# A change to a kernel

A Trainium2 kernel in raw Bass. Each change is traced through the code before it is run; then its result is given, and at the end why.

## The inputs

From the reference program:

~~~python
D_MODEL = 1024
BATCH = 1
SEQ = 256
DEPTH = 2
CHUNK = 64
N_A = DEPTH // 2
N_B = DEPTH - N_A
N_DENSE = (DEPTH + 1) // 2
N_MOE = DEPTH // 2
RET_HEADS = 8
RET_DK = D_MODEL // RET_HEADS
RET_DV = 2 * D_MODEL // RET_HEADS
RET_IN = 2 * RET_HEADS * RET_DK + 2 * RET_HEADS * RET_DV
ROPE_BASE = 10000.0
SB_HEADS = 16
SB_DH = D_MODEL // SB_HEADS
Q_BLOCK = 128
FF_DENSE = 2816
N_EXPERTS = 8
TOP_K = 2
FF_EXPERT = 3584
EPS = 1e-6
kernel_name = "yoco_retention_stickbreaking_moe_adaln"
_drawn_inputs = setup_inputs
def setup_inputs(seed: int = 0) -> dict:
    key = jax.random.key(seed)
    ks = jax.random.split(key, 24)
    D = D_MODEL
    def nrm(k, shape, fan_in, s=1.0):
        return jax.random.normal(k, shape, jnp.float32) * (s * fan_in ** -0.5)
    def gain(k, shape):
        return 1.0 + 0.02 * jax.random.normal(k, shape, jnp.float32)
    x = jax.random.normal(ks[0], (BATCH, SEQ, D), jnp.float32)
    c = jax.random.normal(ks[1], (BATCH, D), jnp.float32)
    offset = jax.random.randint(ks[2], (BATCH, 1), 0, 4096, dtype=jnp.int32)
    positions = offset + jnp.arange(SEQ, dtype=jnp.int32)[None, :]
    return {
        "x": x,
        "c": c,
        "positions": positions,
        "ada_w": nrm(ks[3], (DEPTH, D, 6 * D), D, 0.5),
        "ada_b": 0.02 * jax.random.normal(ks[4], (DEPTH, 6 * D), jnp.float32),
        "norm_mix": gain(ks[5], (DEPTH, D)),
        "norm_ff": gain(ks[6], (DEPTH, D)),
        "ret_w_in": nrm(ks[7], (N_A, D, RET_IN), D),
        "ret_gn": gain(ks[8], (N_A, RET_HEADS * RET_DV)),
        "ret_w_out": nrm(ks[9], (N_A, RET_HEADS * RET_DV, D), RET_HEADS * RET_DV),
        "kv_ada_w": nrm(ks[10], (D, 2 * D), D, 0.5),
        "kv_ada_b": 0.02 * jax.random.normal(ks[11], (2 * D,), jnp.float32),
        "kv_norm": gain(ks[12], (D,)),
        "kv_w": nrm(ks[13], (D, 2 * SB_HEADS * SB_DH), D),
        "sb_w_q": nrm(ks[14], (N_B, D, SB_HEADS * SB_DH), D),
        "sb_w_out": nrm(ks[15], (N_B, SB_HEADS * SB_DH, D), SB_HEADS * SB_DH),
        "ff_w_in": nrm(ks[16], (N_DENSE, D, 2 * FF_DENSE), D),
        "ff_w_out": nrm(ks[17], (N_DENSE, FF_DENSE, D), FF_DENSE),
        "moe_router": nrm(ks[18], (N_MOE, D, N_EXPERTS), D),
        "moe_w_in": nrm(ks[19], (N_MOE, N_EXPERTS, D, 2 * FF_EXPERT), D),
        "moe_w_out": nrm(ks[20], (N_MOE, N_EXPERTS, FF_EXPERT, D), FF_EXPERT),
        "final_norm": gain(ks[21], (D,)),
    }
def setup_inputs(seed=0):
    import zlib
    import numpy as np
    out = dict(_drawn_inputs(seed))
    spreads = {}
    factors = {'norm_mix': 5.543,
     'norm_ff': 4.844,
     'ret_gn': 8.0,
     'kv_ada_b': 6.269,
     'kv_norm': 25.569,
     'final_norm': 7.467}
    for name, (base, spread) in spreads.items():
        noise = np.random.default_rng([zlib.crc32(name.encode()), seed]).standard_normal(out[name].shape)
        drawn = base * np.exp(spread * noise) if base else spread * noise
        out[name] = __import__('jax').numpy.asarray(drawn.astype(out[name].dtype))
    for name, factor in factors.items():
        out[name] = (out[name] * factor).astype(out[name].dtype)
    return out
~~~

## The kernel

This version passes the check below. Parts that the changes do not touch are left out, as marked.

~~~python
from contextlib import ExitStack
import numpy as np
import concourse.bass as bass
from concourse import mybir
P = 128
S = 256
D = 1024
NB = S // P
KC = D // P
TW = 512
RET_HEADS, DK, DV, CHUNK = 8, 128, 256, 64
PAIRS = RET_HEADS // 2
SB_HEADS, DH = 16, 64
# ... lines 14 to 19 left out
RAW, RING = 6, 3
DMA_SCRATCH = 2048
PAIR_STEPS = 5
HALF = 2048
# ... lines 24 to 27 left out
U_SBO = U_KV + 12
# ... lines 29 to 32 left out
SH, SC, G = 0, 8, 16
MIX0, FF0, KVM, MIX1, FF1 = 0, 24, 48, 64, 88
V_MIX, V_FF, V_KVN, V_GN, V_C = 112, 128, 144, 152, 168
def trunk(nc, x_d, c_d, pos_d, ada_w, ada_b, norm_mix, norm_ff, ret_w_in, ret_gn, ret_w_out, kv_ada_w,
# ... lines 37 to 42 left out
    with ctx:
# ... lines 44 to 48 left out
        w_hi = sb("w_hi", [P, RING, HALF], f32r)
        w_lo = sb("w_lo", [P, RING, HALF], f32r)
        x = sb("x", [P, NB, D])
        hT_hi = sb("hT_hi", [P, KC, S], f32r)
        hT_lo = sb("hT_lo", [P, KC, S], f32r)
# ... lines 54 to 61 left out
        before = sb("before", [P, P])
        after = sb("after", [P, P])
# ... lines 64 to 66 left out
        modc = sb("modc", [P, 112])
        cond = sb("cond", [P, KC])
        scol = sb("scol", [P, 5, KC])
# ... lines 70 to 78 left out
        ps = ctx.enter_context(nc.psum_tensor("ps", [P, 8, 512], f32))
# ... lines 80 to 110 left out
        def h32_at(q, b):
            return (h32_0 if q == 0 else h32)[:, b, :, :]
# ... lines 113 to 139 left out
        hk_hi = hT_hi[:, :, :].rearrange("p c s -> p (c s)").rearrange("p (b d) -> p b d", b=NB)
        hk_lo = hT_lo[:, :, :].rearrange("p c s -> p (c s)").rearrange("p (b d) -> p b d", b=NB)
# ... lines 142 to 183 left out
        xT_done = sem("xT_done"); h32a_ok = sem("h32a_ok"); h32b_ok = sem("h32b_ok"); h_hi_ok = sem("h_hi_ok"); h_ok = sem("h_ok")
# ... lines 185 to 384 left out
        def _(pool):
# ... lines 386 to 398 left out
            def diagonal(g, dg, col, tiles):
                pool.wait_ge(mod_ok, tiles)
                pool.tensor_tensor(dg, ident[:, :].unsqueeze(1).to_broadcast([P, KC, P]),
                                   modc[:, col:col + KC].unsqueeze(2).to_broadcast([P, KC, P]),
                                   ALU.mult).then_inc(diag_ok, 1)
            def rope(i):
# ... lines 405 to 417 left out
                pool.tensor_tensor(o2, ta, tb, ALU.add).then_inc(roped, 1)
# ... lines 419 to 438 left out
        def _(pe):
            def passes(out, a_hi, a_lo, b_hi, b_lo, first, last):
                pe.matmul(out, a_hi, b_hi, start=first, stop=False)
                pe.matmul(out, a_hi, b_lo, start=False, stop=False)
                return pe.matmul(out, a_lo, b_hi, start=False, stop=last)
            def landed(c, m, q):
                pe.wait_ge(lo_done, before_half(c, m) + (q + 1))
            def by_rows(c, m, a_hi, a_lo, kc0, blocks, bank0, first, last_one):
                s = c % RING
                for t in range(2):
                    landed(c, m, t)
                    for b in range(blocks):
                        tok = slice(b * P, (b + 1) * P)
                        for n in range(2):
                            cols = slice(t * D + n * TW, t * D + (n + 1) * TW)
                            last = passes(ps[:, bank0 + 2 * b + n, :], a_hi[:, kc0 + t, tok], a_lo[:, kc0 + t, tok],
                                          w_hi[:, s, cols], w_lo[:, s, cols], first and t == 0, last_one and t == 1)
                    last.then_inc(w_used, 1)
            def block_rows(c, a_hi, a_lo, kc0, b, bank0, first, last_one):
                s, tok = c % RING, slice(b * P, (b + 1) * P)
                for t in range(2):
                    if b == 0:
                        landed(c, 0, t)
                    for n in range(2):
                        cols = slice(t * D + n * TW, t * D + (n + 1) * TW)
                        last = passes(ps[:, bank0 + n, :], a_hi[:, kc0 + t, tok], a_lo[:, kc0 + t, tok],
                                      w_hi[:, s, cols], w_lo[:, s, cols], first and t == 0, last_one and t == 1)
# ... lines 466 to 473 left out
            def transpose_x(n, b):
                pe.wait_ge(xn_ok, NB * n + b + 1)
                for c in range(KC):
                    last = pe.transpose(ps[:, 2 * b + c // 4, (c % 4) * P:(c % 4 + 1) * P],
                                        (xn0 if n == 0 else xn)[:, b, c * P:(c + 1) * P], ident[:, :])
                    if c % 4 == 3:
                        last.then_inc(xT_done, 1)
            def turn_over(bank, times):
                for _ in range(times):
                    pe.transpose(ps[:, bank, 0:P], ident[:, :], ident[:, :])
            def run_up(bank, a, b, times):
                for _ in range(times):
                    pe.matmul(ps[:, bank, :], a, b, start=True, stop=True)
            def broadcast_gate(g, dg, bank, parts=range(2)):
                pe.wait_ge(diag_ok, g + 1)
                for n in parts:
                    last = pe.matmul(ps[:, bank + n, :], ones[:, :],
                                     dg[:, 4 * n:4 * n + 4, :].rearrange("p c q -> p (c q)"), start=True, stop=True)
                if 1 in parts:
                    last.then_inc(gbc_done, 1)
            pe.wait_ge(const_ok, 1)
            pe.wait_ge(small_in, 8 * 16)
            pe.transpose(ps[:, 4, 0:P], rows[:, 0, :], ident[:, :])
            pe.transpose(ps[:, 4, P:P + 48], rows[0:48, 1, :], ident[0:48, 0:48]).then_inc(vecT_done, 1)
            reduce_ada(0, 6)
            transpose_x(0, 0)
            transpose_x(0, 1)
            pe.wait_ge(cond_ok, 1)
            pe.wait_ge(first_in, 32)
            for c in range(4):
                for kc in range(KC):
                    cols = slice(kc % 4 * TW + c * P, kc % 4 * TW + (c + 1) * P)
                    last = pe.matmul(ps[:, 5, c:c + 1], ada_first[:, kc // 4, cols], cond[:, kc:kc + 1],
                                     start=kc == 0, stop=kc == KC - 1)
            last.then_inc(first_done, 1)
            reduce_ada(1, 7)
            pe.wait_ge(mod_ok, 1)
            reduce_ada(2, 6)
            pe.wait_ge(hi_done, 1)
            run_up(4, w_hi[:, 0, 0:P], w_hi[:, 0, 0:TW], 12)
            def transpose_r(i):
                pe.wait_ge(r_ok, i + 1)
                for c in range(4):
                    for b in range(NB):
                        last = pe.transpose(ps[:, 6 + c // 2, (c % 2) * S + b * P:(c % 2) * S + (b + 1) * P],
                                            gs[:, b, c * P:(c + 1) * P], ident[:, :])
                last.then_inc(outT_done, 1)
            def tile(c, m, banks):
                for h in range(2):
                    s = (c + h) % RING
                    for t in range(4):
                        if t % 2 == 0:
                            landed(c + h, m, t // 2)
                        kc = 4 * h + t
                        cols = slice(t * TW, (t + 1) * TW)
                        for b, bank in enumerate(banks):
                            tok = slice(b * P, (b + 1) * P)
                            last = passes(ps[:, bank, :], hT_hi[:, kc, tok], hT_lo[:, kc, tok],
                                          w_hi[:, s, cols], w_lo[:, s, cols], kc == 0, kc == KC - 1)
# ... lines 533 to 548 stand in the diff
                        block_half(c, h, b, bank, q)
            def mix(i):
                pe.wait_ge(pt_ok, i + 1)
                pe.wait_ge(v_ev, i + 1)
                for hd in range(2):
                    vc = slice(hd * DV, (hd + 1) * DV)
                    pe.matmul(ps[:, 4, vc], PT[:, hd, 0:P], v_t[:, 0, vc], start=True, stop=True)
                    pe.matmul(ps[:, 5, vc], PT[:, hd, P:S], v_t[:, 0, vc], start=True, stop=False)
                    last = pe.matmul(ps[:, 5, vc], PT[:, hd, S:384], v_t[:, 1, vc], start=False, stop=True)
                last.then_inc(pv_done, 1)
            def pair_of_heads(i, m):
                later = not isinstance(i, int)
                if later:
                    pe.wait_ge(qk_ev, i)
                    pe.wait_ge(mod_ok, 2 * i + 1)
                if later:
                    tile(0, m, (0, 1))
                else:
                    tile_by_blocks(0, (0, 1), 0)
                if later:
                    pe.wait_ge(mod_ok, 2 * i + 2)
                    mix(i - 1)
                    pe.wait_ge(qk_ev, i + 1)
                    reduce_ada(4, 0, m - 1)
                    pe.wait_ge(gs_ok, i)
                tile(2, m, (2, 3))
                if later:
                    transpose_r(i - 1)
                pe.wait_ge(roped, i + 1)
                for g in range(4):
                    for b in range(NB):
                        last = pe.transpose(ps[:, 4 + g // 2, (g % 2) * S + b * P:(g % 2) * S + (b + 1) * P],
                                            qkr[:, b, g * P:(g + 1) * P], ident[:, :])
                last.then_inc(qkT_done, 1)
                pe.wait_ge(v_ev, i + 1)
                tile(4, m, (2, 3))
                pe.wait_ge(qkT_ev, i + 1)
                reduce_ada(3, 4, m)
                if later:
                    pe.wait_ge(r32_ok, i)
                else:
                    pe.wait_ge(mod_ok, 3)
                for hd in range(2):
                    pe.matmul(ps[:, 6 + hd, 0:S], qkT[:, 2 + hd, 0:P], qkT[:, hd, :], start=True, stop=True)
                    last = pe.matmul(ps[:, 6 + hd, S:384], qkT[:, 2 + hd, P:S], qkT[:, hd, P:S], start=True, stop=True)
                last.then_inc(sc_done, 1)
            pair_of_heads(0, 0)
            with pe.Fori(0, PAIRS - 1) as k:
                pair_of_heads(k + 1, k + 1)
            pe.wait_ge(v_ev, PAIRS)
            for b in range(NB):
                if b == 1:
                    pe.wait_ge(gs_ok, PAIRS)
                block_rows(U_OUT, rT_hi, rT_lo, 0, b, 2 * b, True, False)
            for m in range(1, 5):
# ... lines 604 to 670 left out
            def columns(c, first, end, bank0, q, a_hi, a_lo):
                for n in range(first, end):
                    cn, s = c + n // 2, (c + n // 2) % RING
                    pe.wait_ge(h_ok, 4 * q + 3 + n // 2)
                    landed(cn, 0, n % 2)
                    for t in (2 * (n % 2), 2 * (n % 2) + 1):
                        kc = 4 * (n // 2) + t
                        for k in range(4):
                            wc = slice(t * TW + k * P, t * TW + (k + 1) * P)
                            o = ps[:, bank0 + k // 2, (k % 2) * S:(k % 2 + 1) * S]
                            pe.matmul(o, w_hi[:, s, wc], a_hi[:, kc, :], start=kc == 0 and k % 2 == 0, stop=False,
                                      skip_group_check=True)
                            pe.matmul(o, w_hi[:, s, wc], a_lo[:, kc, :], start=False, stop=False,
                                      skip_group_check=True)
                            last = pe.matmul(o, w_lo[:, s, wc], a_hi[:, kc, :], start=False, stop=kc == KC - 1,
                                             skip_group_check=True)
                    last.then_inc(w_used, 1)
            def token_rows(c, n, bank0, step, a_hi, a_lo, kc0, first, last_one):
                landed(c, 0, n)
                for t in (2 * n, 2 * n + 1):
                    cols = slice(t * TW, (t + 1) * TW)
                    for b in range(NB):
                        tok = slice(b * P, (b + 1) * P)
                        last = passes(ps[:, bank0 + step * b, :], a_hi[:, kc0 + t, tok], a_lo[:, kc0 + t, tok],
                                      w_hi[:, c % RING, cols], w_lo[:, c % RING, cols], first and t == 0,
                                      last_one and t == 3)
                last.then_inc(w_used, 1)
            def values(n):
                token_rows(U_KV + 10 + n // 2, n % 2, 4, 1, hT_hi, hT_lo, 4 * (n // 2), n < 2, n >= 2)
            def out_rows(h, t, n):
                token_rows(U_SBO + 2 * h + t, n, 4 - 4 * t, 1, oT_hi, oT_lo, 4 * h, h == 0, h == 1)
            def out_block(b, t):
                c, tok = U_SBO + 2 + t, slice(b * P, (b + 1) * P)
                for kc in range(4):
                    if b == 0 and kc % 2 == 0:
                        landed(c, 0, kc // 2)
                    cols = slice(kc * TW, (kc + 1) * TW)
                    last = passes(ps[:, 4 - 4 * t + b, :], oT_hi[:, 4 + kc, tok], oT_lo[:, 4 + kc, tok],
                                  w_hi[:, c % RING, cols], w_lo[:, c % RING, cols], False, kc == 3)
# ... lines 710 to 718 left out
            def scores(c):
# ... lines 720 to 724 left out
                for h in range(2):
                    r = slice(DH * h, DH * (h + 1))
# ... lines 727 to 739 left out
            def mix_values(c):
# ... lines 741 to 747 left out
                for h in range(2):
                    o = ps[DH * h:DH * (h + 1), 6 + c % 2, :]
                    vc = slice((2 * c + h) * DH, (2 * c + h + 1) * DH)
# ... lines 751 to 759 left out
            columns(U_KV + 2, 0, 4, 6, 2, hT_hi, hT_lo)
# ... lines 761 to 763 left out
            columns(U_KV + 6, 0, 1, 6, 2, hT_hi, hT_lo)
            scores(0)
            reduce_last(24)
            columns(U_KV + 6, 1, 2, 6, 2, hT_hi, hT_lo)
            scores(1)
            columns(U_KV + 6, 2, 3, 6, 2, hT_hi, hT_lo)
            tails(0)
            columns(U_KV + 6, 3, 4, 6, 2, hT_hi, hT_lo)
# ... lines 772 to 816 left out
            first_w = w_hi[:, U_MOE % RING, 0:TW]
# ... lines 818 to 856 left out
            def up_first(c, m, ne):
                for h in range(2):
                    s = (c + h) % RING
                    pe.wait_ge(hgh_ok, 2 * ne + h + 1)
                    for t in range(4):
                        if t % 2 == 0:
                            landed(c + h, m, t // 2)
                        kc, cols = 4 * h + t, slice(t * TW, (t + 1) * TW)
                        pe.matmul(ps[:, 0, :], hg_hi[:, kc, :], w_hi[:, s, cols], start=kc == 0, stop=False)
                        pe.matmul(ps[:, 0, :], hg_hi[:, kc, :], w_lo[:, s, cols], start=False, stop=False)
                    pe.wait_ge(hgl_ok, 2 * ne + h + 1)
                    for t in range(4):
                        kc, cols = 4 * h + t, slice(t * TW, (t + 1) * TW)
                        last = pe.matmul(ps[:, 0, :], hg_lo[:, kc, :], w_hi[:, s, cols], start=False, stop=kc == KC - 1)
                        if t % 2:
                            last.then_inc(w_used, 1)
            def up(c, m, bank):
                for h in range(2):
                    s = (c + h) % RING
                    for t in range(4):
                        if t % 2 == 0:
                            landed(c + h, m, t // 2)
                        kc, cols = 4 * h + t, slice(t * TW, (t + 1) * TW)
                        last = passes(ps[:, bank, :], hg_hi[:, kc, :], hg_lo[:, kc, :], w_hi[:, s, cols],
                                      w_lo[:, s, cols], kc == 0, kc == KC - 1)
                        if t % 2:
                            last.then_inc(w_used, 1)
            def up_few(c, m, bank):
                for h in range(2):
                    s = (c + h) % RING
                    for t in range(4):
                        if t % 2 == 0:
                            landed(c + h, m, t // 2)
                        kc, cols = 4 * h + t, slice(t * TW, (t + 1) * TW)
                        pe.matmul(ps[:, bank, :], f_hg[:, kc, :], w_hi[:, s, cols], start=kc == 0, stop=False)
                        last = pe.matmul(ps[:, bank, :], f_hg[:, kc, :], w_lo[:, s, cols], start=False,
# ... lines 893 to 899 left out
            def down_few(c, m, n):
                pe.wait_ge(eTl_ok, n + 1)
                for h in range(2):
                    s = (c + h) % RING
                    for t in range(2):
                        landed(c + h, m, t)
                        for k in range(2):
                            cols = slice(t * D + k * TW, t * D + (k + 1) * TW)
                            pe.matmul(ps[:, 6 + k, :], f_eT[:, 2 * h + t, :], w_hi[:, s, cols], start=False, stop=False,
                                      skip_group_check=True)
                            last = pe.matmul(ps[:, 6 + k, :], f_eT[:, 2 * h + t, :], w_lo[:, s, cols], start=False,
                                             stop=False, skip_group_check=True)
                        last.then_inc(w_used, 1)
            def down_by_columns(c, m, n, p):
                pe.wait_ge(eTl_ok, n + 1)
                for k in range(2):
                    for h in range(2):
                        s = (c + h) % RING
                        for t in range(2):
                            if k == 0:
                                landed(c + h, m, t)
                            kc, cols = 2 * h + t, slice(t * D + k * TW, t * D + (k + 1) * TW)
                            last = passes(ps[:, 4 + k, :], eT_hi[:, kc, :], eT_lo[:, kc, :], w_hi[:, s, cols],
                                          w_lo[:, s, cols], False, kc == 3)
# ... lines 924 to 927 left out
            def scatter_by_columns(ne, p):
                pe.wait_ge(hotT_ok, ne + 1)
                for n in range(2):
# ... lines 931 to 934 left out
                    for b in range(NB):
                        o, cols = ps[:, 2 + 2 * b + n, :], slice(n * TW, (n + 1) * TW)
# ... lines 937 to 951 left out
            def gather_rows(pick, bank, done):
                for n in range(2):
                    cols = slice(n * TW, (n + 1) * TW)
# ... lines 955 to 959 left out
            def gather_first(p):
                ne = NL * p
                pe.wait_ge(hot_ok, ne + 1)
                for n in range(2):
                    cols = slice(n * TW, (n + 1) * TW)
# ... lines 965 to 995 left out
            def scatter_rows(banks, back, done):
                for b in range(NB):
                    for n in range(2):
                        o, cols = ps[:, banks[b] + n, :], slice(n * TW, (n + 1) * TW)
# ... lines 1000 to 1070 left out
                else:
                    transpose_product(n)
            gather_first(0)
            pe.wait_ge(npass_ok, 1)
            npass = pe.value_load(npass_t[0:1, 0:1], min_val=1, max_val=2)
            with pe.Fori(0, npass) as p:
                m0 = NE * ET * p
                with pe.If(p):
                    gather_first(p)
                up_first(U_MOE, m0, NL * p)
                pe.wait_ge(nil_ok, 1)
                for k in range(2):
                    pe.matmul(ps[:, 6 + k, :], nil, hk_hi[:, 0, 0:TW], start=True, stop=True)
                up(U_MOE + 2, m0, 1)
                pe.wait_ge(gbc_ev, 4)
                transpose_product(m0)
                step(1, m0, NL * p, p)
                with pe.Fori(0, NL - 1) as e:
                    ne = NL * p + e
                    me = EU * ne
                    for j in range(2, EU + 2):
                        step(j, me, ne, p, (NL - 1) * p + e)
                ne = NL * p + (NL - 1)
                me = EU * ne
                for j in range(2, EU):
                    step(j, me, ne, p)
                down_by_columns(U_MOE + MOE_U - 2, me, me + (EU - 1), p)
                scatter_by_columns(ne, p)
        @block.scalar
        def _(act):
            steps = Chain(act, achain)
            def split_quarters(c, m, first, end):
                for n in range(first, end):
                    cn, cols = c + n // 2, slice(n % 2 * HALF // 2, (n % 2 + 1) * HALF // 2)
                    if n == first or n % 2 == 0:
                        act.wait_ge(w_in[cn % RAW], 32 * (cn // RAW + 1) + 32 * m)
                    if cn >= RING:
                        act.wait_ge(w_used, before_half(cn - RING, m) + (n % 2 + 1))
                    act.activation(w_hi[:, cn % RING, cols], raw[:, cn % RAW, cols], ACT.Copy).then_inc(hi_done, 1)
            def split(c, m=0):
                split_quarters(c, m, 0, 2)
            def root_table():
                act.activation(stat[:, 18:19], eps[:, :], ACT.Sqrt)
            def root_mean_square(n, b):
                if 0 < n < 4:
                    act.wait_ge(x_ok, NB * (n - 1) + b + 1 + (n == 3 and b == 1))
                if n == 4 and b == 0:
                    act.wait_ge(yacc_ok, NB * NL * npass)
                    act.wait_ge(f_yacc_ok, NB * npass)
                act.activation((xn0 if n == 0 else xq if n == 3 else xn)[:, b, :], x[:, b, :], ACT.Square,
                               accum_out=stat[:, b:b + 1]).then_inc(ss_ok, 1)
                act.wait_ge(ss_ok, NB * n + b + 1)
                act.activation(stat[:, 4 + b:5 + b], stat[:, b:b + 1], ACT.Sqrt, bias=eps[:, :],
                               scale=1.0 / D).then_inc(rs_ok, 1)
            def head_roots(i):
# ... lines 1126 to 1141 stand in the diff
                                   ACT.Copy).then_inc(h_hi_ok, 1)
            def gate_out(g, tile, bank):
                act.wait_ge(gbc_done, g + 1)
                act.activation(tile[:, :].rearrange("p (n q) -> p n q", n=2), ps[:, bank:bank + 2, :],
                               ACT.Copy).then_inc(gbc_ev, 1)
            for row, g, src in ((112, 0, norm_mix.rearrange("l (r c) -> (l r) c", c=P)),
                                (0, 1, norm_ff.rearrange("l (r c) -> (l r) c", c=P)),
                                (16, 1, kv_norm.rearrange("(r c) -> r c", c=P)),
                                (24, 1, ret_gn[0].rearrange("(r c) -> r c", c=P)),
                                (40, 1, c_d[0].rearrange("(r c) -> r c", c=P))):
                act.dma_start(rows[row:row + src.shape[0], g, :], src).then_inc(small_in, 16)
            act.wait_ge(vec_ok, 1)
            act.activation(cond[:, :], vec[:, V_C:V_C + KC], ACT.Silu).then_inc(cond_ok, 1)
            act.wait_ge(x_in, 16)
            root_table()
            for b in range(NB):
                root_mean_square(0, b)
            act.wait_ge(ang_ok, 1)
            act.activation(sin[:, :, :], red, ACT.Sin).then_inc(rt_ok, 1)
            act.activation(cos[:, :, :], tmp_r, ACT.Sin).then_inc(rt_ok, 1)
            split(0)
            split(1)
            split(2)
            for b in range(NB):
                modulate(0, 0, b, MIX0 + SH, 0)
            def high_r(i):
                act.wait_ge(r32_ok, i + 1)
                act.activation(rT_hi[:, ds(i * 4, 4), :], r32, ACT.Copy).then_inc(rTh_ok, 1)
            def pair_of_heads(i, m):
                later = not isinstance(i, int)
                if later:
                    split(2, m)
                split(3, m)
                if later:
                    act.wait_ge(roped, i)
                act.wait_ge(w_used, before_half(2, m))
                act.activation(qk, ps[:, 0:2, :], ACT.Copy).then_inc(qk_ev, 1)
                split(4, m)
                if later:
                    head_roots(i - 1)
                split(5, m)
                if later:
                    act.wait_ge(pv_done, i)
                act.wait_ge(w_used, before_half(4, m))
                act.activation(v_t, ps[:, 2:4, :], ACT.Copy).then_inc(v_ev, 1)
                split(6, m)
                if later:
                    high_r(i - 1)
                act.wait_ge(qkT_done, i + 1)
                if later:
                    act.wait_ge(sc_done, i)
                act.activation(qkT.rearrange("p (n c) s -> p n (c s)", n=2), ps[:, 4:6, :], ACT.Copy)\
                   .then_inc(qkT_ev, 1)
                split(7, m)
                if later:
# ... lines 1197 to 1247 left out
            def kq_out(n):
# ... lines 1249 to 1251 left out
                act.activation(dst.rearrange("p (n c) s -> p n (c s)", n=2), ps[:, bank:bank + 2, :], ACT.Copy,
                               scale=DH ** -0.5 if n % 2 else 1.0).then_inc(kq_ev, 1)
# ... lines 1254 to 1256 left out
            def decline(c):
# ... lines 1258 to 1262 left out
                act.activation(b0, b0, ACT.Exp, scale=-1.0).then_inc(e_ok, 1)
                act.wait_ge(e_ok, c + 1)
                act.activation(at_buf(c, 0), at_buf(c, 0), ACT.Ln, bias=ones[:, 0:1]).then_inc(sm_ok, 1)
# ... lines 1266 to 1337 left out
            def normed_high(b, n, width):
                cols = slice(n * width, (n + 1) * width)
                act.wait_ge(rr_ok, b + 1)
                act.activation(hk_hi[:, b, cols], x[:, b, cols], ACT.Copy, scale=stat[:, 6 + b:7 + b]).then_inc(hk_hi_ok, 1)
# ... lines 1342 to 1347 left out
            act.activation(stat[:, 53:54], stat[:, 52:53], ACT.Identity, bias=eps[:, :], scale=1.0 / D).then_inc(rb_ok, 1)
# ... lines 1349 to 1352 left out
            act.activation(stat[:, 5:6], stat[:, 1:2], ACT.Sqrt, bias=stat[:, 53:54], scale=1.0 / D).then_inc(rs_ok, 1)
# ... lines 1354 to 1360 left out
            def first_rows(p):
# ... lines 1362 to 1364 left out
                for i in range(2):
# ... lines 1366 to 1369 left out
                    for c in range(4 * i, 4 * i + 2):
                        ins = act.activation(hg32[:, c, :], ps[:, 4 + 2 * i, (c % 2) * P:(c % 2 + 1) * P], ACT.Identity,
                                             bias=modc[:, FF1 + SH + c:FF1 + SH + c + 1], scale=scol[:, 4, c:c + 1])
# ... lines 1373 to 1393 left out
            def gathered_scaled(ne, bank):
                act.wait_ge(hgT_done, ne + 1)
                for c in range(4):
                    ins = act.activation(hg32[:, c, :], ps[:, bank, c * P:(c + 1) * P], ACT.Identity,
                                         bias=modc[:, FF1 + SH + c:FF1 + SH + c + 1], scale=scol[:, 4, c:c + 1])
# ... lines 1399 to 1407 left out
            def few_scaled(p):
                act.wait_ge(f_hgT_done, p + 1)
                for c in range(KC):
                    ins = act.activation(hg32[:, c, 0:CAP], ps[:, 2 + c // 4, (c % 4) * P:(c % 4) * P + CAP], ACT.Identity,
                                         bias=modc[:, FF1 + SH + c:FF1 + SH + c + 1], scale=scol[:, 4, c:c + 1])
# ... lines 1413 to 1494 left out
            for k in range(2):
                for b in range(NB):
# ... lines 1497 to 1502 left out
                    cols = slice(k * TW, (k + 1) * TW)
                    act.activation(xn[:, b, cols], x[:, b, cols], ACT.Square,
                                   accum_out=stat[:, 20 + 2 * k + b:21 + 2 * k + b]).then_inc(ssh_ok, 1)
                    if k == 1:
                        act.wait_ge(ssh_ok, NB + b + 1)
                        act.wait_ge(bias_ok, 1)
                        act.activation(stat[:, 4 + b:5 + b], stat[:, 22 + b:23 + b], ACT.Sqrt, bias=stat[:, 50 + b:51 + b],
                                       scale=1.0 / D).then_inc(rs_ok, 1)
        @block.vector
        def _(dve):
            steps = Chain(dve, vchain)
            v = nc.vector
            def split_quarters(c, m, first, end):
                for n in range(first, end):
                    cn, cols = c + n // 2, slice(n % 2 * HALF // 2, (n % 2 + 1) * HALF // 2)
                    dve.wait_ge(hi_done, before_half(cn, m) + (n % 2 + 1))
                    v.tensor_tensor(w_lo[:, cn % RING, cols], raw[:, cn % RAW, cols],
                                    w_hi[:, cn % RING, cols].bitcast(f32), ALU.subtract).then_inc(lo_done, 1)
            def split(c, m=0):
                split_quarters(c, m, 0, 2)
            def ada_steps(u, first, end, k=0):
                a, k8 = acc[:, u % 2, :], 16 * k
                for kc in range(first, end):
                    h, cols = kc // 4, slice(kc % 4 * TW, (kc % 4 + 1) * TW)
                    if kc == 0 and u >= 2:
                        dve.wait_ge(acc_red, u - 1 + 2 * k)
                    if kc % 4 == 0:
                        dve.wait_ge(ada_in[h], 16 * (u + 1) + 32 * k)
                    if kc == 0:
                        ins = v.tensor_scalar(a, ada[:, h, cols], cond[:, 0:1], None, ALU.mult)
                    else:
                        dve.wait_ge(ada_step, 8 * u + kc + k8)
                        ins = v.scalar_tensor_tensor(a, ada[:, h, cols], cond[:, kc:kc + 1], a, ALU.mult, ALU.add)
                    ins.then_inc(ada_step, 1)
            def woven(c, m, quarters, u, chunks, k=0):
                (q0, q1), (s0, s1) = quarters, chunks
                done = s0
                for q in range(q0, q1):
                    split_quarters(c, m, q, q + 1)
                    upto = s0 + (s1 - s0) * (q - q0 + 1) // (q1 - q0)
                    ada_steps(u, done, upto, k)
                    done = upto
            def mod_out(u, bank, k=0):
                t = u if u < 3 else u + 1
                dve.wait_ge(acc_red, u + 1 + 2 * k)
                if u > 0:
                    dve.wait_ge(mod_ok, u + 2 * k)
                steps.link(v.tensor_reduce(tsum[:, :], ps[:, bank, :].rearrange("p (c q) -> p c q", c=4), AX.X, ALU.add))
                col = slice(4 * t, 4 * t + 4) if isinstance(k, int) and k == 0 else ds(8 * k + 4 * t, 4)
                v.tensor_tensor(modc[:, col], tsum[:, :], vec[:, col], ALU.add).then_inc(mod_ok, 1)
            def scale_col(q, at_scale, gain, tiles):
                dve.wait_ge(mod_ok, tiles)
                v.scalar_tensor_tensor(scol[:, q, :], modc[:, at_scale:at_scale + KC], 1.0, vec[:, gain:gain + KC],
                                       ALU.add, ALU.mult).then_inc(scol_ok, 1)
            def normed(n, b):
                dve.wait_ge(rs_ok, NB * n + b + 1)
                steps.link(v.reciprocal(stat[:, 6 + b:7 + b], stat[:, 4 + b:5 + b]))
# ... lines 1560 to 1573 stand in the diff
                                    hi[:, 4 * i:4 * i + 4, b * P:(b + 1) * P].bitcast(f32),
                                    ALU.subtract).then_inc(h_ok, 1)
            def add_gated(n, b, gate, tmp):
                if b == 0:
                    dve.wait_ge(y_ok, n + 1)
                else:
                    dve.wait_ge(w_used, before_half((U_FF, U_KV, U_MOE)[n]))
                t = tmp[:, b, :].rearrange("p (n q) -> p n q", n=2)
                if n == 2 and b == 1:
                    for k in range(2):
                        cols = slice(k * TW, (k + 1) * TW)
                        steps.link(v.tensor_tensor(tmp[:, b, cols], ps[:, 4 - 4 * k + b, :], gate[:, cols], ALU.mult))
                        v.tensor_tensor(x[:, b, cols], x[:, b, cols], tmp[:, b, cols], ALU.add).then_inc(x_ok, 1)
                    return
                if n == 2:
                    for k in range(2):
                        cols = slice(k * TW, (k + 1) * TW)
                        ins = v.tensor_tensor(tmp[:, b, cols], ps[:, 4 - 4 * k + b, :], gate[:, cols], ALU.mult)
                else:
                    bank = 4 * n + 2 * b
                    ins = v.tensor_tensor(t, ps[:, bank:bank + 2, :], gate[:, :].rearrange("p (n q) -> p n q", n=2),
                                          ALU.mult)
                steps.link(ins)
                v.tensor_tensor(x[:, b, :], x[:, b, :], tmp[:, b, :], ALU.add).then_inc(x_ok, 1)
            dve.wait_ge(vecT_done, 1)
            v.tensor_copy(vec[:, :], ps[:, 4, 0:176]).then_inc(vec_ok, 1)
            dve.wait_ge(cond_ok, 1)
            ada_steps(0, 0, 8)
            dve.wait_ge(pos_in, 32)
            steps.link(v.tensor_copy(stat[:, 8:10], pos_i[:, :]))
            for b in range(NB):
                ins = v.tensor_scalar(ang[:, b, :], freq, stat[:, 8 + b:9 + b], None, ALU.mult)
            steps.link(ins)
            big = 1.5 * 2.0 ** 23
            steps.link(v.tensor_scalar(kk, ang, float(1 / (2 * np.pi)), big, ALU.mult, ALU.add))
            steps.link(v.tensor_scalar(kk, kk, big, None, ALU.subtract))
            p1 = 6.28125
            p2 = float(np.float32(np.round((2 * np.pi - p1) * 2 ** 20) / 2 ** 20))
            p3 = float(2 * np.pi - p1 - p2)
            steps.link(v.scalar_tensor_tensor(red, kk, -p1, ang, ALU.mult, ALU.add))
            steps.link(v.scalar_tensor_tensor(red, kk, -p2, red, ALU.mult, ALU.add))
            steps.link(v.scalar_tensor_tensor(red, kk, -p3, red, ALU.mult, ALU.add))
            pi = float(np.nextafter(np.float32(np.pi), np.float32(0)))
            steps.link(v.tensor_scalar(red, red, pi, -pi, ALU.min, ALU.max))
            steps.link(v.scalar_tensor_tensor(tmp_r, red, -1.0, red, ALU.mult, ALU.max))
            v.tensor_scalar(tmp_r, tmp_r, -1.0, float(np.pi / 2), ALU.mult, ALU.add).then_inc(ang_ok, 1)
            for b in range(NB):
                normed(0, b)
            ada_steps(1, 0, 8)
            mod_out(0, 6)
            ada_steps(2, 0, 8)
            mod_out(1, 7)
            dve.wait_ge(first_done, 1)
            v.tensor_tensor(modc[:, 12:16], ps[:, 5, 0:4], vec[:, 12:16], ALU.add).then_inc(first_ok, 1)
            mod_out(2, 6)
# ... lines 1629 to 1650 left out
            def group_norm(i):
# ... lines 1652 to 1664 left out
                for n in range(4):
                    b, hd = n // 2, n % 2
                    cols = slice(hd * DV, (hd + 1) * DV)
# ... lines 1668 to 1672 left out
                for n in range(4):
                    b, hd = n // 2, n % 2
                    cols = slice(hd * DV, (hd + 1) * DV)
# ... lines 1676 to 1760 left out
            def mod_last(u):
# ... lines 1762 to 1764 left out
                steps.link(v.tensor_reduce(tsum[:, :], ps[:, bank, :].rearrange("p (c q) -> p c q", c=4), AX.X,
                                           ALU.add))
                v.tensor_tensor(modc[:, 4 * u + 4:4 * u + 8], tsum[:, :], vec[:, 4 * u + 4:4 * u + 8],
                                ALU.add).then_inc(mod_ok, 1)
# ... lines 1769 to 1778 left out
            def softplus(c):
# ... lines 1780 to 1782 left out
                steps.link(v.scalar_tensor_tensor(b1, z, 0.0, b0, ALU.max, ALU.add))
# ... lines 1784 to 1845 left out
            v.tensor_tensor(rws, rw, scol[:, 4, :].unsqueeze(2).to_broadcast([P, KC, NE]), ALU.mult)
            steps.link(v.tensor_tensor(rsh, rw, modc[:, FF1 + SH:FF1 + SH + KC].unsqueeze(2).to_broadcast([P, KC, NE]),
                                       ALU.mult))
            v.tensor_reduce(shw, rsh.rearrange("p k e -> p e k"), AX.X, ALU.add).then_inc(rws_ok, 1)
# ... lines 1850 to 1853 left out
            def normed_low(b, n, width):
                cols = slice(n * width, (n + 1) * width)
# ... lines 1856 to 1866 left out
            def choose(b):
                dve.wait_ge(rt_done, b + 1)
                steps.link(v.scalar_tensor_tensor(logit[:, b, :], ps[:, 6 + b, 0:NE], stat[:, 6 + b:7 + b], sh_e, ALU.mult,
                                                  ALU.add))
# ... lines 1871 to 1879 left out
                v.tensor_tensor(sel[:, b, :], oh1[:, b, :], oh2[:, b, :], ALU.add).then_inc(sel_ok, 1)
# ... lines 1881 to 1916 left out
            v.tensor_scalar(npass_t[:, :], stat[:, 16:17], 1.0, None, ALU.add).then_inc(npass_ok, 1)
# ... lines 1918 to 1925 left out
            def gathered_scaled(ne, bank):
                dve.wait_ge(hgT_done, ne + 1)
                for c in range(4, KC):
                    ins = v.tensor_scalar(hg32[:, c, :], ps[:, bank + 1, (c - 4) * P:(c - 3) * P], scol[:, 4, c:c + 1],
                                          modc[:, FF1 + SH + c:FF1 + SH + c + 1], ALU.mult, ALU.add)
# ... lines 1931 to 1941 left out
            def few_product(ne, n):
                dve.wait_ge(eT_done, n + 1)
                for bank, out, ok in ((2, fe_g, fg_sum_ok), (3, fe32, fu_sum_ok)):
                    halves = ps[:, bank, :].rearrange("p (c k s) -> p c s k", c=4, k=2)
                    v.tensor_reduce(out, halves, AX.X, ALU.add).then_inc(ok, 1)
# ... lines 1947 to 1957 left out
            def accumulate(done, count, banks, e, ok):
                for b in range(NB):
                    dve.wait_ge(done, count + (b + 1))
                    xb = x[:, b, :].rearrange("p (n q) -> p n q", n=2)
                    v.scalar_tensor_tensor(xb, ps[:, banks[b]:banks[b] + 2, :], gate_t[:, b, ds(e, 1)], xb,
                                           ALU.mult, ALU.add).then_inc(ok, 1)
# ... lines 1964 to 2012 left out
            def rows_scaled(p, i):
# ... lines 2014 to 2017 left out
                for c in range(4 * i + 2, 4 * i + 4):
                    ins = v.tensor_scalar(hg32[:, c, :], ps[:, 5 + 2 * i, (c % 2) * P:(c % 2 + 1) * P],
                                          scol[:, 4, c:c + 1], modc[:, FF1 + SH + c:FF1 + SH + c + 1], ALU.mult, ALU.add)
# ... lines 2021 to 2029 left out
            steps.link(v.tensor_scalar(stat[:, 10:12], stat[:, 34:36], 1.0, None, ALU.add))
# ... lines 2031 to 2035 left out
            for b in range(NB):
                ins = v.scalar_tensor_tensor(gate_e[:, b, :], oh2[:, b, :], stat[:, 14 + b:15 + b], gate_e[:, b, :],
                                             ALU.mult, ALU.add)
# ... lines 2039 to 2051 left out
            v.tensor_tensor(turn_id[:, 0:NL], slot_no[:, 0:NL], beyond, ALU.add)
# ... lines 2053 to 2055 left out
            v.tensor_tensor(by_turn[:, :, 0:NL], by_expert[:, :, 0:NL], step_t, ALU.add)
            steps.link(v.tensor_reduce(by_turn[:, :, NL:NE], few_t, AX.X, ALU.add))
# ... lines 2058 to 2060 left out
            with dve.Fori(0, npass) as p:
# ... lines 2062 to 2088 left out
                for k in range(2):
                    cols = slice(k * TW, (k + 1) * TW)
# ... lines 2091 to 2101 left out
                for k in range(2):
                    cols = slice(k * TW, (k + 1) * TW)
                    for b in range(NB):
# ... lines 2105 to 2108 left out
                        ins = v.scalar_tensor_tensor(x[:, b, cols], ps[:, 2 + 2 * b + k, :], gate_t[:, b, NL - 1:NL], x[:, b, cols],
                                                     ALU.mult, ALU.add)
# ... lines 2111 to 2116 left out
                v.tensor_scalar(slot_t[:, :, 0:NL], slot_t[:, :, 0:NL], -float(P), None, ALU.add)
                steps.link(v.tensor_scalar(slot_t[:, :, NL:NE], slot_t[:, :, NL:NE], -float(CAP), None, ALU.add))
                steps.leave(npass)
            dve.wait_ge(ssh_ok, NB)
            v.tensor_scalar(stat[:, 50:52], stat[:, 20:22], 1.0 / D, EPS, ALU.mult, ALU.add).then_inc(bias_ok, 1)
# ... lines 2122 to 2129 left out
        self.engine, self.semaphore, self.n, self.base, self.kept = engine, semaphore, 0, 0, []
# ... lines 2131 to 2148 left out
    both = np.concatenate([table[:, :P, :], table[:, P:, P:]], axis=2)
# ... lines 2150 to 2167 left out
~~~

## The check

Each version is built for the chip and then run in the instruction-level simulator with its race detector on. The run must end, and the outputs must be finite and agree with the reference within bounds. A version can fail by a data race, a semaphore race, a deadlock, NaN or inf, wrong values, a read of memory that it has not written, or a refusal by the build. The simulator fills memory that was never written with NaN and refuses most reads of bytes that still belong to an earlier tile.

## Change 1, to the kernel above

~~~diff
--- before.py
+++ after.py
@@ -533,16 +533,21 @@
                         if t % 2:
                             last.then_inc(w_used, 1)
             def block_half(c, h, b, bank, q):
-                pe.wait_ge(h_ok, 4 * q + 2 * b + h + 1)
                 s, tok = (c + h) % RING, slice(b * P, (b + 1) * P)
+                pe.wait_ge(h_hi_ok, 4 * q + 2 * b + h + 1)
                 for t in range(4):
                     if b == 0 and t % 2 == 0:
                         landed(c + h, 0, t // 2)
                     kc, cols = 4 * h + t, slice(t * TW, (t + 1) * TW)
-                    last = passes(ps[:, bank, :], hT_hi[:, kc, tok], hT_lo[:, kc, tok], w_hi[:, s, cols],
-                                  w_lo[:, s, cols], kc == 0, kc == KC - 1)
+                    pe.matmul(ps[:, bank, :], hT_hi[:, kc, tok], w_hi[:, s, cols], start=kc == 0, stop=False)
+                    pe.matmul(ps[:, bank, :], hT_hi[:, kc, tok], w_lo[:, s, cols], start=False, stop=False)
+                pe.wait_ge(h_ok, 4 * q + 2 * b + h + 1)
+                for t in range(4):
+                    kc, cols = 4 * h + t, slice(t * TW, (t + 1) * TW)
+                    last = pe.matmul(ps[:, bank, :], hT_lo[:, kc, tok], w_hi[:, s, cols], start=False, stop=kc == KC - 1)
                     if b == 1 and t % 2:
                         last.then_inc(w_used, 1)
+                return last
             def tile_by_blocks(c, banks, q):
                 for b, bank in enumerate(banks):
                     for h in range(2):
@@ -1126,16 +1131,17 @@
                 act.wait_ge(var_ok, i + 1)
                 act.activation(stat[:, 24:28], mv[:, :, 1], ACT.Sqrt, bias=eps[:, :]).then_inc(sd_ok, 1)
             def modulate(q, n, b, shift, hT_free, dst=hT_hi):
-                act.wait_ge(xT_done, 4 * n + 2 * b + 1)
                 act.wait_ge(scol_ok, q + 1)
-                if q == 3:
-                    act.wait_ge(h_ok, 4 * 2 + 2 * b + 1)
-                for c in range(4):
-                    ins = act.activation(h32_at(q, b)[:, c, :], ps[:, 2 * b, c * P:(c + 1) * P], ACT.Identity,
-                                         bias=modc[:, shift + c:shift + c + 1], scale=scol[:, q, c:c + 1])
-                ins.then_inc(h32a_ok, 1)
                 for i in range(2):
-                    act.wait_ge(h32b_ok if i else h32a_ok, NB * q + b + 1)
+                    act.wait_ge(xT_done, 4 * n + 2 * b + i + 1)
+                    if q == 3:
+                        act.wait_ge(h_ok, 4 * 2 + 2 * b + i + 1)
+                    for c in range(4 * i, 4 * i + 2):
+                        ins = act.activation(h32_at(q, b)[:, c, :], ps[:, 2 * b + i, (c % 4) * P:(c % 4 + 1) * P], ACT.Identity,
+                                             bias=modc[:, shift + c:shift + c + 1], scale=scol[:, q, c:c + 1])
+                    ins.then_inc(h32a_ok, 1)
+                    act.wait_ge(h32a_ok, 4 * q + 2 * b + i + 1)
+                    act.wait_ge(h32b_ok, 4 * q + 2 * b + i + 1)
                     if hT_free and i == 0 and b == 0:
                         act.wait_ge(w_used, before_half(hT_free))
                     act.activation(dst[:, 4 * i:4 * i + 4, b * P:(b + 1) * P], h32_at(q, b)[:, 4 * i:4 * i + 4, :],
@@ -1560,14 +1566,15 @@
                 v.tensor_scalar((xn0 if n == 0 else xq if n == 3 else xn)[:, b, :], x[:, b, :], stat[:, 6 + b:7 + b],
                                 None, ALU.mult).then_inc(xn_ok, 1)
             def modulate(q, n, b, shift, dst=hT_lo, hi=hT_hi):
-                dve.wait_ge(xT_done, 4 * n + 2 * b + 2)
                 dve.wait_ge(scol_ok, q + 1)
-                if q == 3:
-                    dve.wait_ge(h_ok, 4 * 2 + 2 * b + 2)
-                for c in range(4, KC):
-                    ins = v.tensor_scalar(h32_at(q, b)[:, c, :], ps[:, 2 * b + 1, (c - 4) * P:(c - 3) * P],
-                                          scol[:, q, c:c + 1], modc[:, shift + c:shift + c + 1], ALU.mult, ALU.add)
-                ins.then_inc(h32b_ok, 1)
+                for i in range(2):
+                    dve.wait_ge(xT_done, 4 * n + 2 * b + i + 1)
+                    if q == 3:
+                        dve.wait_ge(h_ok, 4 * 2 + 2 * b + i + 1)
+                    for c in range(4 * i + 2, 4 * i + 4):
+                        ins = v.tensor_scalar(h32_at(q, b)[:, c, :], ps[:, 2 * b + i, (c % 4) * P:(c % 4 + 1) * P],
+                                              scol[:, q, c:c + 1], modc[:, shift + c:shift + c + 1], ALU.mult, ALU.add)
+                    ins.then_inc(h32b_ok, 1)
                 for i in range(2):
                     dve.wait_ge(h_hi_ok, 4 * q + 2 * b + i + 1)
                     v.tensor_tensor(dst[:, 4 * i:4 * i + 4, b * P:(b + 1) * P], h32_at(q, b)[:, 4 * i:4 * i + 4, :],
~~~

### Trace

1. The diff, hunk by hunk.
 - `block_half` (PE): each half now issues eight matmuls reading `hT_hi` after a wait on `h_hi_ok`, then four reading `hT_lo` after the old `h_ok` wait. `w_used` increments move to the second loop, and it returns `last`.
 - Scalar `modulate`: one pass over chunks 0..3 from bank `2 * b` becomes, for i = 0 and 1, chunks 4i, 4i+1 from bank `2 * b + i`. `h32a_ok` rises twice per (q, b). Waits on `h32a_ok` and `h32b_ok` use `4 * q + 2 * b + i + 1`.
 - Vector `modulate`: chunks 4..7 from bank `2 * b + 1` become chunks 4i+2, 4i+3 from bank `2 * b + i`. `h32b_ok` rises twice per (q, b).

2. PE counts. The scalar copy increments `h_hi_ok` twice per (q, b), so 4q+2b+h+1 names half h of block b. For q=0: (b0,h0) waits for 1, (b0,h1) for 2, (b1,h0) for 3, (b1,h1) for 4. The copy for half h writes `dst[:, 4 * i:4 * i + 4, ...]`, which is kc 4h..4h+3. The first loop reads exactly those. `h_ok` has the same numbering and guards `hT_lo` before the second loop.

3. Does a weight slot go free too early? `w_used` rises only for b == 1, after the lo matmuls with t=1 and t=3. By then the first loop has issued all hi reads of `w_hi` and `w_lo` for this half. The tensor engine's matmuls complete in program order, so the first increment covers columns of t=0,1 and the second those of t=2,3. There are still two increments per half. The second loop's `w_hi` reads need no new `landed`, since the first loop waited for both quarters when b == 0 and block 1 follows on the same queue.

4. Accumulation flags. For bank 0 at kc=0, `start=True` comes on the first hi matmul; kc=7's lo matmul has `stop=True`. All other matmuls have start False. One group per bank, blocks in turn, so no second start falls inside a group. The sum is only reordered in fp32.

5. Does PE overwrite transposes still being read, now that it starts on `h_hi_ok`? `tile_by_blocks(0, (0, 1), 0)` writes bank 0 first, after `h_hi_ok` >= 1. That copy came after `act.wait_ge(h32a_ok, 1)` and `act.wait_ge(h32b_ok, 1)`, so both engines' reads of bank 0 are complete. Bank 1 (chunks 4..7 of block 0) is written after `h_hi_ok` >= 3, later than the copy for value 2, which waited for both counters at 2. Closed by those two waits.

6. Semaphore values of the new hand-off. For q=0, b=0: `h32a_ok` is 1 then 2; b=1: 3 then 4; q=1 starts at 5 = 4*1+0+0+1. q=3, b=1, i=1 gives 16, four q values times four. `h32b_ok` matches. Each has one producer engine in the printed lines. Other users of these semaphores, if any, are in left-out lines.

7. Can it deadlock? Scalar at i=0 waits for the vector engine's i=0 increment. Vector goes through i=0 and i=1 with only `scol_ok`, `xT_done` and, for q=3, `h_ok` of q=2 ahead, then waits for `h_hi_ok`. `xT_done` for i=1 comes from `transpose_x` at c == 7, needing nothing from the scalar copy. Vector's q=3, i=0 wait is 8+2b+1, produced by its own q=2 call. No cycle.

8. Buffer reuse of `h32` at q=3. Scalar at i=0 writes chunks 0,1; their last foreign reader is vector's half-0 subtract, counted by 8+2b+1. At i=1 it writes 4,5 after 8+2b+2. Vector writing 2,3 needs scalar's q=2 copy of half 0 finished; that `h_ok` value is itself behind `h_hi_ok`. The ownership swap of chunks 2,3 and 4,5 is covered. For q=0 the alias behind `h32_0` is left out.

9. Is each transposed chunk read from the right place? `transpose_x` writes chunk c at bank `2 * b + c // 4`, column `(c % 4) * P`. Scalar i=0 reads chunks 0,1 in bank 2b, columns 0..255; vector i=0 reads chunks 2,3 in bank 2b, columns 256..511. At i=1 it is bank 2b+1, chunks 4,5 and 6,7. `xT_done` 4n+2b+i+1 is the increment after the last chunk of that bank. Values are right.

10. What orders the two engines' reads of one bank? At q=0, b=0, i=0 the gates are, on scalar, `scol_ok` >= 1 and `xT_done` >= 1, and on vector the very same pair. Scalar then runs two activations on `ps[:, 0, 0:256]`, vector two `tensor_scalar` on `ps[:, 0, 256:512]`, on all 128 partitions. The first cross wait, on `h32b_ok`, comes after scalar's reads; vector has none before its own. Nothing separates them. Different columns do not help: as the Trainium skill's PSUM page states, two different engines on one bank and quadrant collide, read against read and disjoint columns included, with an error and wrong data. Before the change the split was bank `2 * b` for scalar and `2 * b + 1` for vector.

11. Could program order hide it? At q=0 scalar may come from `split(2)` and vector from left-out lines, so timing there cannot be stated. The same shape recurs for every b and i: bank 1 at i=1, banks 2 and 3 for b=1, and for every q that calls `modulate`. Vector's i=1 reads are also not ordered against scalar's i=1 reads: vector proceeds without waiting for scalar, and scalar's `h32b_ok` wait at i=0 only names vector's i=0. The missing order holds on any schedule. Elsewhere, `first_rows` reads bank `4 + 2 * i` on scalar while `rows_scaled` reads `5 + 2 * i` on vector, and `gathered_scaled` splits `bank` and `bank + 1`, consistent with keeping these engines in separate banks.

12. Weighing. PE reordering, counters, reuse and liveness close. The one fault is the unordered scalar and vector access to one PSUM bank, met in the first `modulate`, before any wrong value could be compared. The remaining doubt is whether the detector counts two reads as a bank conflict; a hidden user of the renumbered counters is a smaller one. The forecast is a PSUM bank conflict.

Verdict before the run: it fails with a data race (chance of passing: 17 in 100).

### Result

The version failed with a data race.

~~~text
PsumBankConflict: PSUM bank conflict (core 0): DVE READ(ps) and the earlier Activation READ(ps) both use PSUM bank 0, partitions 0-31, and nothing orders them: the earlier instruction is Activation instruction #20 and engine DVE is only synchronized with Activation instructions through #15.
Prior Instruction I-6153 : ACT Activation wait:S[xT_done]>=1 out=[dt.float32@FA_set+2048:[[9216, 128], [1, 128]]] in=[dt.float32@ps_set:[[4096, 128], [1, 128]], dt.float32@modc_set:[[112, 128], [1, 1]], dt.float32@scol_set:[[40, 128], [1, 1]], 0] func=ActivationFunctionType.Identity 
Current Instruction I-8134 : DVE TensorScalarPtr wait:S[xT_done]>=1 out=[dt.float32@FA_set+2304:[[9216, 128], [1, 128]]] in=[dt.float32@ps_set+256:[[4096, 128], [1, 128]], dt.float32@scol_set+2:[[40, 128], [1, 1]], dt.float32@modc_set+2:[[112, 128], [1, 1]]] op0=AluOpType.mult reverse0=False op1=AluOpType.add reverse1=False apply_transpose=False is_tensor_scalar_addr=False is_scalar_tensor_tensor=False is_tensor_tensor_scan=False negate_second_output=False 
~~~

## Trying a fix

Step 10 found this. The message's Activation I-6153 reads chunk 0 of `ps` bank 0, and DVE I-8134 reads chunk 2 at `ps_set+256`, both behind `xT_done` >= 1. DVE is synchronized through Activation #15, not #20. A vector wait on `h32a_ok` supplies the order.

~~~diff
--- before.py
+++ after.py
@@ -1572,4 +1572,5 @@
                     if q == 3:
                         dve.wait_ge(h_ok, 4 * 2 + 2 * b + i + 1)
+                    dve.wait_ge(h32a_ok, 4 * q + 2 * b + i + 1)
                     for c in range(4 * i + 2, 4 * i + 4):
                         ins = v.tensor_scalar(h32_at(q, b)[:, c, :], ps[:, 2 * b + i, (c % 4) * P:(c % 4 + 1) * P],
~~~

Each bank is now read by scalar, then by vector; scalar's next reads are in the other bank, and its q=3 reads wait for `h_ok` from q=2. No cycle forms: scalar raises `h32a_ok` before it waits for the matching `h32b_ok`. The half split and the early tensor start stay. The remaining risks are left-out users of the renumbered counters and left-out callers of `block_half`, likely few, so a pass is favoured. Chance of passing: 77 in 100.

The patched version passed the check.

The run confirms that one vector wait on `h32a_ok` orders the two readers of each bank; the patched version was not run on a chip. It cures the fault. It gives up the overlap of scalar's and vector's PSUM reads within a half, while the split by halves and the early start in `block_half` stay. No other printed place needs mending.

## Why change 1 failed

The rule comes from the PSUM page of the Trainium skill: two engines may not use one bank and quadrant unordered, even for reads of disjoint columns. Before the change, scalar `modulate` kept to bank `2 * b` and vector to bank `2 * b + 1`, so no wait between them was needed.

A chip would be harmed where the reads overlap: the page reports `PSUM_COLLISION` and mostly wrong data for colliding ScalarE and VectorE reads. This kernel was not run on a chip.

The trace in hindsight. The forecast was right, and step 10 decided it. The result settles the doubt of step 12: the checker does count two reads as a bank conflict. Step 11's further conflicts follow from the printed lines but were not seen in a run, since the first conflict ended it; in the patched version the same wait covers every q, b and i. Step 7 described a vector engine that did not wait for scalar before its PSUM reads; it now does, and the pass shows no deadlock. The pass also agrees with steps 2 to 5 on `block_half`, which the patched version keeps unchanged. Steps 6 and 8 left other users of the counters and the alias behind `h32_0` to left-out lines, and the pass brought up no fault there.

To carry over. When a change redistributes PSUM accesses among TensorE, ScalarE and VectorE, list the bank and quadrants each engine reads or writes at every step, and find a wait, or a chain of waits, between any two accesses by different engines in one bank and quadrant. A shared wait on the producer, or disjoint columns, does not order the two readers.
